# A change to a kernel

A Trainium2 kernel in raw Bass. Each change is traced through the code before it is run; then its result is given, and at the end why.

## The inputs

From the reference program:

~~~python
D_MODEL = 1024
BATCH = 1
SEQ = 256
DEPTH = 2
CHUNK = 64
Q_BLOCK = 128
PLE_DIM = 256
MLA_HEADS = 4
MLA_NOPE = 64
MLA_ROPE = 32
MLA_V = 64
MLA_Q_RANK = 192
MLA_KV_RANK = 128
ROPE_THETA = 10000.0
DIFF_HEADS = 4
DIFF_QK = 64
DIFF_V = 2 * DIFF_QK
SB_HEADS = 4
SB_D = 64
REL_BUCKETS = 32
REL_MAX_DIST = 128
N_EXPERTS = 16
N_GROUPS = 4
EXPERTS_PER_GROUP = N_EXPERTS // N_GROUPS
TOP_K = 2
D_EXPERT = 512
MLA_IN = MLA_Q_RANK + MLA_KV_RANK + MLA_ROPE
DIFF_IN = 2 * DIFF_HEADS * 2 * DIFF_QK + DIFF_HEADS * DIFF_V
SB_IN = 3 * SB_HEADS * SB_D
D_IN = MLA_IN + DIFF_IN + SB_IN
D_MIX = MLA_HEADS * MLA_V + DIFF_HEADS * DIFF_V + SB_HEADS * SB_D
DEEPNORM_ALPHA = (2 * DEPTH) ** 0.25
DEEPNORM_BETA = (8 * DEPTH) ** -0.25
EPS = 1e-5
NEG_INF = -1e30
N_META = 16
GRID_W = 64
BLOCK = 128
FRONT_PAD = BLOCK - N_META
EPS_2 = 1e-6
D_FF = 4 * D_MODEL
A_HEADS = 4
A_DK = 128
A_DV = 128
A_CHUNK = 64
A_CONV = 5
A_QKW = A_HEADS * A_DK
A_VW = A_HEADS * A_DV
B_HEADS = 8
B_KV = 2
def setup_inputs(seed=0):
    out = dict(first_inputs(seed))
    for name, value in second_inputs(seed + 1).items():
        if name != "x":
            out[name + "_2"] = value
    return out
def setup_inputs(seed=0):
    import zlib
    import numpy as np
    out = dict(_drawn_inputs(seed))
    spreads = {}
    factors = {'mla_q_norm': 8.0,
     'mla_kv_norm': 4.355,
     'attn_norm_g_2': 3.746,
     'a_out_norm_g_2': 6.909,
     'b_q_norm_g_2': 8.0,
     'b_k_norm_g_2': 8.0,
     'b_sink_2': 8.0,
     'c_q_norm_g_2': 8.0,
     'c_k_norm_g_2': 8.0}
    for name, (base, spread) in spreads.items():
        noise = np.random.default_rng([zlib.crc32(name.encode()), seed]).standard_normal(out[name].shape)
        drawn = base * np.exp(spread * noise) if base else spread * noise
        out[name] = __import__('jax').numpy.asarray(drawn.astype(out[name].dtype))
    for name, factor in factors.items():
        out[name] = (out[name] * factor).astype(out[name].dtype)
    return out
~~~

## The kernel

This version passes the check below. Parts that the changes do not touch are left out, as marked.

~~~python
import concourse.bass as bass
from concourse import mybir
from contextlib import ExitStack
import numpy as np
import math
F32 = mybir.dt.float32
F32R = mybir.dt.float32r
I32 = mybir.dt.int32
ALU = mybir.AluOpType
ACT = mybir.ActivationFunctionType
AX = mybir.AxisListType
P = 128
DM = 1024
KC = DM // P
S = 256
NT = S // P
# ... lines 17 to 49 left out
N_META, GRID_W, LEVELS = 16, 64, 7
HB = P // 2
BLOCKS = (slice(0, HB), slice(HB, P))
NT2 = NT + 1
LT = S + N_META
EPS2 = 1e-6
D_FF = 4 * DM
A_H, A_D, A_CONV = 4, 128, 5
A_W = A_H * A_D
NA = 3 * A_H
B_H, B_KV, B_HD, B_WIN = 8, 2, 64, 128
B_QW, B_KVW = B_H * B_HD, B_KV * B_HD
# ... lines 62 to 65 left out
BA = 4 * A_H
KVB = BA + 2 * B_KVW
TOKP = NT2 * P
def rows(t):
    return P if t < NT else N_META
def cols(t):
    return slice(t * P, t * P + rows(t))
def const_tables():
    parts, at, n = [], {}, 0
# ... lines 75 to 79 left out
        at[name] = (n, a.shape[1])
# ... lines 81 to 97 left out
    for lev in range(LEVELS):
# ... lines 99 to 112 left out
    meta = np.arange(N_META) - N_META
# ... lines 114 to 117 left out
    for name, fn in (("ax_cos", np.cos), ("ax_sin", np.sin)):
# ... lines 119 to 122 left out
CONST, CAT, CONST1, CONST2 = const_tables()
EDGE_BUCKETS = [b for b, _ in sorted(T5_EDGES, key=lambda x: x[1])]
NSLOT = 6
SLOT_W = 4096
def program(nc, A, out):
    ctx = ExitStack()
    with ctx:
# ... lines 130 to 133 left out
        def sb_pair(name, n):
            at = (nc.sbuf_base + 31) // 32 * 32
            return sb(name, n), nc.alloc_sbuf_tensor_at(name + "_r", [P, n], F32R, offset=at)
        ps = ctx.enter_context(nc.psum_tensor("ps", [P, 8, 512], F32))
        ring, ring_r = sb_pair("ring", NSLOT * SLOT_W)
# ... lines 139 to 142 left out
        ln_par = sb("ln_par", 2 * DM)
# ... lines 144 to 156 left out
        def C(name):
            a, n = CAT[name]
            if a < CONST1:
                return consts[:, a:a + n]
            return ln_par[:, a - CONST1:a - CONST1 + n] if a < CONST2 else bias_t[:, a - CONST2:a - CONST2 + n]
        ident = C("ident")
# ... lines 163 to 267 left out
        qkvF = view(3312, NA * TOKP, pat="p (c s) -> p c s", c=NA)
        tzT = view(7920, A_H * LT, pat="p (c s) -> p c s", c=A_H)
        tqb = view(9456, NT2 * B_QW, pat="p (t n) -> p t n", t=NT2)
        tkvb = view(10992, NT2 * KVB, pat="p (t n) -> p t n", t=NT2)
        cacc = view(11808, 8 * LT, pat="p (c s) -> p c s", c=8)
        ktok = view(0, NT2 * A_W, pat="p (t h d) -> p t h d", t=NT2, h=A_H)
        vtok = view(1536, NT2 * A_W, pat="p (t h d) -> p t h d", t=NT2, h=A_H)
        qp = y_t[:, 0:NT2 * B_QW].rearrange("p (t n) -> p t n", t=NT2)
        WORK2 = 2 * SLOT_W
        def work(a, n, **kw):
            v = ring[:, WORK2 + a:WORK2 + a + n]
            if kw:
                v = v.rearrange(kw.pop("pat"), **kw)
            return v
        def heads(v):
# ... lines 283 to 295 stand in the diff
        resid = [heads(work(11264 + d * 512, 512)) for d in range(2)]
        vnew = [heads(work(12288 + d * 512, 512)) for d in range(2)]
        kdec = [heads(work(13312 + d * 512, 512)) for d in range(2)]
        oacc = work(14336, NT2 * A_W, pat="p (t n) -> p t n", t=NT2)
        sq_w = work(3 * SLOT_W, NT2 * (B_QW + B_KVW), pat="p (h d) -> p h d", d=B_HD)
        wo32 = work(14336, 4 * LT, pat="p (k s) -> p k s", k=4)
        qpT = work(0, 4 * LT, pat="p (h s) -> p h s", h=4)
        kpT = work(1088, LT)
        w_prob = [work(a, 4 * LT, pat="p (h w) -> p h w", h=4) for a in (1408, 2496, 6656)]
        w_pT = [work(a, 3 * 512, pat="p (b h q) -> p b h q", b=3, h=4) for a in (3584, 5120)]
# ... lines 306 to 319 left out
        uT_lo = h_r[:, 0:KC * LT].rearrange("p (k s) -> p k s", s=LT)
# ... lines 321 to 329 left out
        yw_hi, yd_hi = (view(a, 4 * LT, of=arena_r, pat="p (k s) -> p k s", k=4) for a in (9456, 0))
# ... lines 331 to 352 left out
        gcl, egc, edec, egl = tiny2(48), tiny2(24), tiny2(24), tiny2(24)
# ... lines 354 to 372 left out
        uT_ev = sem("uT_ev")
        pad_zero = sem("pad_zero")
        ab_mm, ab_ev = sem("ab_mm"), sem("ab_ev")
        conv_done, conv_act, sq_ready = sem("conv_done"), sem("conv_act"), sem("sq_ready")
        l2_mm, l2_log, l2_inv, l2_done = sem("l2_mm"), sem("l2_log"), sem("l2_inv"), sem("l2_done")
        s_taken = sem("s_taken")
        tok_mm, tok_ev = sem("tok_mm"), sem("tok_ev")
        qn_ready, qT2_mm, qT2_ev = sem("qn_ready"), sem("qT2_mm"), sem("qT2_ev")
        decay_dve, decay_act, gc_mm = (sem(n) for n in ("decay_dve", "decay_act", "gc_mm"))
        kk_mm, row_in, row_mm, dec_arg, dec_exp, u_init, t_mm, t_ev = (sem(n) for n in (
            "kk_mm", "row_in", "row_mm", "dec_arg", "dec_exp", "u_init", "t_mm", "t_ev"))
        bt_ready, x_mm, x_ev, vw_mm, ut_ready = (sem(n) for n in ("bt_ready", "x_mm", "x_ev", "vw_mm", "ut_ready"))
# ... lines 385 to 389 left out
        uT_full, uT_hi_ev, sq_hi, sq_full = (sem(n) for n in ("uT_full", "uT_hi_ev", "sq_hi", "sq_full"))
# ... lines 391 to 416 left out
        s_mm, s_ready, s_exp = sem("s_mm"), sem("s_ready"), sem("s_exp")
# ... lines 418 to 440 left out
        AB_GROUPS = [(s, j, None, P) for s in range(3) for j in range(4)] \
            + [(s, None, t, n) for s, n in ((5, KVB), (3, B_QW)) for t in range(NT2)] \
            + [(4, j, None, P) for j in range(A_H)]
        NAB = len(AB_GROUPS)
        NAB_FIRST = NAB - 2
# ... lines 446 to 448 left out
        SPLIT = LT // 2
        AB_LAST = [max(i for i, g in enumerate(AB_GROUPS) if g[0] == s) + 1 for s in range(6)]
        C_GROUPS = [(0, t, C_QW) for t in range(NT2)] + [(4 + half, t, 512 * half) for t in range(NT) for half in range(2)]
# ... lines 452 to 463 stand in the diff
        S_BASE = [4 * DEPTH, 4 * DEPTH + 2 * len(ATT[0])]
        P_BASE = [NT * DEPTH, NT * DEPTH + len(ATT[0])]
        base2 = [slot_count(n, DEPTH) for n in range(NSLOT)]
# ... lines 467 to 531 left out
        def _(sp):
# ... lines 533 to 593 left out
            ab_cols = [0, A_W, 2 * A_W, 4 * A_W + BA, 3 * A_W]
            for i, c0 in enumerate(ab_cols):
                wait_last_experts(DEPTH - 1, i)
                sp.dma_start(slot(i, KC), cols_of("w_in_ab", c0, 512)).then_inc(slot_full[i], 16)
            wait_last_experts(DEPTH - 1, 5)
# ... lines 599 to 606 stand in the diff
                if n % 2 == 0:
                    src = A["w_ff1"][L].rearrange("(k p) n -> p k n", p=P)[:, :, bass.ds(j * 512, 512)]
# ... lines 609 to 652 left out
        def _(pool):
# ... lines 654 to 657 left out
        def _(pe):
            def mm(o, lhsT, rhs, a, z):
                return pe.matmul(o, lhsT, rhs, start=a, stop=z)
# ... lines 661 to 681 left out
            for l in range(DEPTH):
# ... lines 683 to 943 left out
                def turn(R, r, i, more):
                    def both(bank, x, n, j, chunks):
# ... lines 946 to 1005 left out
            def project_out(L):
                n = FF_N[L]
                for u in range(8):
                    q = OUT_Q[L][u % 4]
                    if u < 4:
                        pe.wait_ge(uT_ev, OUT_X[L][u])
# ... lines 1012 to 1035 left out
            def residual_in():
                for g in OUT_ORDER:
                    half, tk = g % 2, g // 2
                    pe.wait_ge(res_ev, KC * DEPTH)
                    if 4 + g == MS_BANK[3]:
# ... lines 1041 to 1047 stand in the diff
                    if which == 0:
                        r, (a, b, c) = tile_rows(t), SCORE_BANK
                        if i > 0:
                            pe.wait_ge(s_taken, GRP * (i - 1) + 3)
                        mm(ps[0:r, a, 0:LT], q(t, g, 0), k(g), True, True)
                        if i == 0:
                            pe.wait_ge(dec_arg, 2 * NT2 - 1)
# ... lines 1055 to 1061 left out
                    for hd in range(GRP):
                        if i > 0:
                            pe.wait_ge(s_taken, GRP * (base - ATT_BASE[0] + i - 1) + hd + 1)
                        ins = mm(ps[0:tile_rows(t), hd, 0:LT], q(t, g, hd), k(g), True, True)
                    ins.then_inc(s_mm, 1)
                def turn(i):
                    t, _ = steps[i]
# ... lines 1069 to 1071 left out
                    pe.wait_ge(p_ready, P_BASE[which] + i + 1)
# ... lines 1073 to 1091 left out
                if later_queries:
                    later_queries()
                if gates:
                    gates(0)
                for i in range(len(steps) + 2):
                    if i + 1 < len(steps):
# ... lines 1098 to 1103 stand in the diff
                        turn(i - 1)
                    if i > 1:
                        weigh(i - 2)
# ... lines 1107 to 1111 left out
            def decay_sums():
                pe.wait_ge(decay_dve, 2)
# ... lines 1114 to 1117 left out
            def decay_rows(n):
# ... lines 1119 to 1122 left out
                def gates(t, d):
# ... lines 1124 to 1127 left out
                row(0, *gates(t0, d0)).then_inc(row_mm, 1)
                if n > 0:
                    pe.wait_ge(dec_arg, 2 * n)
                row(1, beta3[:, t0, d0 * 4:d0 * 4 + 4], ident)
                row(2, beta3[:, t1, d1 * 4:d1 * 4 + 4], ident).then_inc(row_in, 1)
                pe.wait_ge(dec_exp, 2 * n + 1)
                row(0, *gates(t1, d1)).then_inc(row_mm, 1)
# ... lines 1135 to 1141 left out
            for i, (s, j, t, n) in enumerate(AB_GROUPS[:NAB_FIRST]):
# ... lines 1143 to 1155 left out
                ins.then_inc(ab_mm, 1)
# ... lines 1157 to 1163 left out
            pe.wait_ge(ab_ev, NAB_FIRST)
# ... lines 1165 to 1176 left out
            def gate_half(n):
                i, j = NAB_FIRST + n // 2, A_H - 2 + n // 2
                if n == 0:
                    pe.wait_ge(dec_arg, 2 * NT2)
                elif n == 2:
                    pe.wait_ge(ab_ev, i)
                w = ring[:, 4 * SLOT_W:5 * SLOT_W].rearrange("p (k n) -> p k n", k=KC)
                for k in range(KC // 2 * (n % 2), KC // 2 * (n % 2) + KC // 2):
# ... lines 1185 to 1215 stand in the diff
                            for r in BLOCKS:
                                ins = mm(ps[r, xb, c], BTC[u][r, hd, :], T_[u][r, hd, :], True, True)
                        else:
# ... lines 1219 to 1226 stand in the diff
                            for r in BLOCKS:
                                ins = mm(ps[r, xb, c], XC[u][r, hd, :], UC[u][r, hd, :], True, True)
# ... lines 1229 to 1265 stand in the diff
                pe.wait_ge(st_ready, i - 1)
                for hd in range(A_H):
                    mm(ps[:, d, hd * P:(hd + 1) * P], qkvF[:, A_H + hd, tc], state[d][:, hd, :], True, True)
                for hd in range(A_H):
                    ins = mm(ps[:, 2 + d, hd * P:(hd + 1) * P], qkvF[:, hd, tc], state[d][:, hd, :], True, True)
# ... lines 1271 to 1302 left out
            def feed_forward(L):
# ... lines 1304 to 1348 left out
                def step(j, d, first=False, last=False):
# ... lines 1350 to 1390 left out
            def later_queries():
# ... lines 1392 to 1401 left out
        def _(act):
            chain = [0]
            def link(ins):
                ins.then_inc(act_chain, 1)
                chain[0] += 1
                act.wait_ge(act_chain, chain[0])
            def copy(o, i, scale=1.0):
                return act.activation(o, i, ACT.Copy, scale=scale)
# ... lines 1410 to 1419 left out
            def load_ln(n):
                l, which = n // 2, n % 2 + 1
# ... lines 1422 to 1444 left out
            for l in range(DEPTH):
# ... lines 1446 to 1462 left out
                def sides(first, end):
                    a, _ = CAT["t5_step"]
# ... lines 1465 to 1670 left out
            def attend(which, probs, pTs, tile_rows, between=None):
                steps, base = ATT[which], ATT_BASE[which]
                def exps(i):
                    t, g = steps[i]
                    r = tile_rows(t)
                    act.wait_ge(s_ready, base + i + 1)
                    if which == 0:
                        act.activation(sk2[0:r, 4 * i:4 * i + 4], sk2[0:r, 4 * i:4 * i + 4], ACT.Exp)
                    for hd in range(GRP):
                        c = 4 * i + hd
                        ins = act.activation(probs[i % 3][0:r, hd, :], probs[i % 3][0:r, hd, :], ACT.Exp,
                                             bias=nm2[0:r, c:c + 1], accum_out=sm2[0:r, c:c + 1])
                    ins.then_inc(s_exp, 1)
                def outputs(i):
                    t, g = steps[i]
                    n = GRP if which else GRP // 2
                    c = n * g
                    act.wait_ge(o_mm, base + i + 1)
                    copy((wo32, uT)[which][:, c:c + n, cols(t)], ps[:, 7, 0:n * tile_rows(t)].rearrange("p (c s) -> p c s", c=n)).then_inc(o_ev, 1)
                    if which == 1:
                        act.wait_ge(o_ev, base + i + 1)
                        copy(yc_hi[:, c:c + n, cols(t)], uT[:, c:c + n, cols(t)]).then_inc(uT_hi_ev, 1)
                exps(0)
                for i, (t, g) in enumerate(steps):
                    r = tile_rows(t)
                    if i + 1 < len(steps):
                        exps(i + 1)
                    if which == 0 and i in (2, 4):
                        n = NAB_FIRST + i // 2 - 1
                        act.wait_ge(ab_mm, n + 1)
                        copy(tzT[:, A_H - 2 + i // 2 - 1, :], ps[:, Z_BANK, 0:LT]).then_inc(ab_ev, 1)
                    act.wait_ge(pT_mm, base + i + 1)
                    for b in range(NT2):
                        ins = copy(pTs[i % 2][0:rows(b), b, :, 0:r], heads(ps[0:rows(b), 4 + b, :])[:, :, 0:r])
                    ins.then_inc(pT_ev, 1)
                    if between:
                        between(i)
                    if i > 0:
                        outputs(i - 1)
                outputs(len(steps) - 1)
            def out_high(L, u):
                if u % 4 == 0:
                    act.wait_ge(slot_full[OUT_SLOT[L][u // 4]], OUT_FULL[L][u // 4])
                act.wait_ge(unit_used, OUT_UNITS[L] + u + 1)
                copy(OUT_HI[L][u], out_unit(ring, L, u)).then_inc(hi_ready, 1)
# ... lines 1716 to 1745 left out
            for i, (s, j, t, n) in enumerate(AB_GROUPS[:NAB_FIRST]):
# ... lines 1747 to 1759 left out
                ins.then_inc(ab_ev, 1)
                c = i - 2
                if 0 <= c < NA:
                    act.wait_ge(conv_done, c + 1)
                    act.activation(qkvF[:, c, 0:S], cacc[:, c % 8, N_META:LT], ACT.Silu)
                    act.activation(qkvF[:, c, S:LT], cacc[:, c % 8, 0:N_META], ACT.Silu).then_inc(conv_act, 1)
# ... lines 1766 to 1768 left out
                for n in range(c, c + 1) if c < 4 else range(2 * c - 4, 2 * c - 2):
                    if n >= 0:
                        act.activation(cacc[:, n, :], qkvF[:, n, 0:LT], ACT.Square).then_inc(sq_ready, 1)
# ... lines 1772 to 1781 left out
            for t in range(NT2):
                copy(qpT[:, :, cols(t)], heads(ps[:, 4 + t, :])[:, :, 0:rows(t)]).then_inc(qT2_ev, 1)
            copy(kpT, ps[:, 7, 0:LT]).then_inc(qT2_ev, 1)
            act.wait_ge(l2_log, 2 * A_H)
# ... lines 1786 to 1824 stand in the diff
                n = FF_N[L]
                def high_part(U, n, d, q, j):
# ... lines 1827 to 1830 left out
                    copy(ff_hi[n % HI_BUFS], ff_unit(ring, d, q)).then_inc(hi_ready, 1)
# ... lines 1832 to 1839 left out
                if L == 0:
                    for t in range(NT2):
                        act.wait_ge(yT_ev, 4 * DEPTH + t + 1)
                        copy(yd_hi[:, :, cols(t)], uT[:, 0:A_H, cols(t)]).then_inc(uT_hi_ev, 1)
# ... lines 1844 to 1853 left out
                for c in range(KC):
                    act.wait_ge(uT_full, KC * (2 * L + 1) + c + 1)
                    copy(uT_hi[:, c, 0:n], uT[:, c, 0:n]).then_inc(uT_hi_ev, 1)
# ... lines 1857 to 1861 left out
                def step(j, d, first=False, last=False):
# ... lines 1863 to 1894 left out
        def _(dve):
            chain = [0]
            def link(ins):
                ins.then_inc(dve_chain, 1)
                chain[0] += 1
                dve.wait_ge(dve_chain, chain[0])
            def tt(o, a, b, op):
                return dve.tensor_tensor(o, a, b, op)
# ... lines 1903 to 1955 left out
            for l in range(DEPTH):
# ... lines 1957 to 2210 left out
                def select(col, r):
                    a, _ = CAT["iota"]
# ... lines 2213 to 2282 left out
            def attend(which, probs, tile_rows, between=None):
                steps, base = ATT[which], ATT_BASE[which]
# ... lines 2285 to 2392 left out
            dve.tensor_copy(tB[:, 0:1], g_t[:, 0:1]).then_inc(decay_dve, 1)
            dve.wait_ge(gc_mm, 1)
            link(dve.tensor_copy(gcl, ps[:, 3, 0:48]))
            tt(edec, gcl[:, 24:48], gcl[:, 0:24], ALU.subtract).then_inc(decay_dve, 1)
            def decays(n):
                for i, (t, d) in enumerate(DEC_PAIRS[n]):
# ... lines 2399 to 2401 left out
                    tt(DECB[t][d], DEC[t][d], heads(ps[:, 1 + i, :]), ALU.mult).then_inc(dec_arg, 1)
            decays(0)
            dve.wait_ge(ab_ev, 4 * 3 + 2 * NT2)
            link(ts(gqs[:, 0:B_HD], p_bq, B_HD ** -0.5, None, ALU.mult))
            w_q, w_k = [], []
            for t in range(NT2):
# ... lines 2408 to 2411 left out
                x = tkvb[:, t, BA:BA + B_KVW].rearrange("p (h d) -> p h d", d=B_HD)
# ... lines 2413 to 2415 left out
            decays(1)
            decays(2)
            def delta_inputs(i):
# ... lines 2419 to 2495 stand in the diff
            def first_residual(i):
                s, d, t = SCAN[i]
                tt(resid[d], vtok[:, t, :, :], per_head(beta_t, i), ALU.mult).then_inc(r_ready, 1)
            def next_residual(i):
                s, d, t = SCAN[i]
                dve.wait_ge(ks_mm, i - 1)
                link(tt(resid[d], heads(ps[:, d, :]), per_head(egc, i), ALU.mult))
# ... lines 2503 to 2518 left out
            def step_out(i):
# ... lines 2520 to 2522 left out
                if s == 0:
                    dve.tensor_copy(state[d], heads(ps[:, d, :])).then_inc(st_ready, 1)
                    link(dve.tensor_copy(O, heads(ps[:, 6 + d, :])))
                    return
                if s == 1:
                    tt(state[d], state[d], heads(ps[:, d, :]), ALU.add).then_inc(st_ready, 1)
                link(tt(O, O, heads(ps[:, 6 + d, :]), ALU.add))
            first_residual(0)
            first_residual(1)
# ... lines 2532 to 2537 stand in the diff
            decayed_keys(2)
            next_residual(3)
# ... lines 2540 to 2545 stand in the diff
            next_residual(5)
            from_state(4, False)
# ... lines 2548 to 2553 left out
            def low_of_delta(t):
                dve.wait_ge(uT_hi_ev, 1 + t + 1)
                tt(uT_lo[:, 0:A_H, cols(t)], uT[:, 0:A_H, cols(t)], yd_hi[:, :, cols(t)].bitcast(F32), ALU.subtract).then_inc(uT_ev, 1)
            for t in range(NT2):
                dve.wait_ge(yT_mm, t + 1)
                tt(uT[:, 0:A_H, cols(t)], ps[:, 2 * t, 0:A_H * rows(t)].rearrange("p (c s) -> p c s", c=A_H), tzT[:, :, cols(t)], ALU.mult).then_inc(yT_ev, 1)
# ... lines 2560 to 2562 left out
            def feed_forward(L):
# ... lines 2564 to 2568 left out
                def low_part(U, n, d, q):
                    dve.wait_ge(hi_ready, U + 1)
                    tt(ff_unit(ring_r, d, q), ff_unit(ring, d, q), ff_hi[n % HI_BUFS].bitcast(F32), ALU.subtract).then_inc(lo_ready, 1)
                def squares_of_relu(j, d):
# ... lines 2573 to 2576 left out
                    tt(fh_lo[d][:, :, 0:FF_N[L]], fh[d][:, :, 0:FF_N[L]], fh_hi[d][:, :, 0:FF_N[L]].bitcast(F32), ALU.subtract).then_inc(f1_ev, 4)
# ... lines 2578 to 2609 left out
                def step(j, d, first=False, last=False):
# ... lines 2611 to 2703 left out
~~~

## The check

Each version is built for the chip and then run in the instruction-level simulator with its race detector on. The run must end, and the outputs must be finite and agree with the reference within bounds. A version can fail by a data race, a semaphore race, a deadlock, NaN or inf, wrong values, a read of memory that it has not written, or a refusal by the build. The simulator fills memory that was never written with NaN and refuses most reads of bytes that still belong to an earlier tile.

## Change 1, to the kernel above

~~~diff
--- before.py
+++ after.py
@@ -283,13 +283,15 @@
             return v.rearrange("p (h d) -> p h d", h=4)
         U_ = [[heads(work((2 * t + d) * 512, 512)) for d in range(2)] for t in range(NT2)]
         QKT = [[heads(work(3072 + (2 * t + d) * 512, 512)) for d in range(2)] for t in range(NT2)]
-        X_ = [heads(work(7168 + u * 2048, 512)) for u in range(4)]
-        BT = [heads(work(7680 + u * 2048, 512)) for u in range(4)]
-        at_space = [work(6144 + u * 2048, 512) for u in range(4)] + [ring[:, 6144 + d * 512:6144 + (d + 1) * 512] for d in range(2)]
-        t_space = [work(6656 + u * 2048, 512) for u in range(4)] + [ring[:, 7168 + d * 512:7168 + (d + 1) * 512] for d in range(2)]
-        ATD, ATO = ([heads(v[:, a:a + 256]) for v in at_space] for a in (0, 256))
-        T_, UC = ([heads(v[:, a:a + 256]) for v in t_space] for a in (0, 256))
-        XC, BTC = ([heads(work(a + u * 2048, 256)) for u in (0, 1, 2, 3, 2, 3)] for a in (7168, 7680))
+        X_ = [heads(work(7168, 512))]
+        BT = [heads(work(7680 + u * 2048, 512)) for u in range(2)]
+        UNIT_AT = [(16, 17, 18, 0, 1, 2), (19, 20, 21, 3, 4, 5), (6, 7, 8, 9, 10, 11), (12, 13, 14, 15, 22, 23)]
+        ATD, UC, BTC, ATO, T_, XC = ([heads(work(8192 + 256 * UNIT_AT[u][i], 256)) for u in range(4)] for i in range(6))
+        NM = N_META
+        ATM, TM, UCM, XCM, BTM = (work(6144 + i * 8 * NM, 8 * NM)[0:NM, :].rearrange("p (d h n) -> p d h n", d=2, h=4) for i in range(5))
+        PSM_KK, PSM_KQ, PSM_X, PSM_V = 0, 64, 128, 256
+        def meta_rows(v):
+            return v.rearrange("p (d h s) -> p d h s", d=2, h=4)[0:NM, :, :, 0:NM]
         DEC = [[heads(ring[:, (2 * t + d) * 512:(2 * t + d + 1) * 512]) for d in range(2)] for t in range(NT2)]
         DECB = [[heads(ring[:, 3072 + (2 * t + d) * 512:3072 + (2 * t + d + 1) * 512]) for d in range(2)] for t in range(NT2)]
         state = [heads(work(10240 + d * 512, 512)) for d in range(2)]
@@ -452,12 +454,15 @@
         NCG = len(C_GROUPS)
         PREP = (2, 0, 1)
         DEC_PAIRS = [[(t, 0), (t, 1)] for t in PREP]
-        META_LEVELS = 4
-        FACTOR_UNITS = ((4, 5), (0, 1), (2, 3))
-        def group_units(chunks):
-            if len(chunks) == 1:
-                return [(chunks[0], d, 4 + d, d, 6 + d) for d in range(2)]
-            return [(t, d, 2 * i + d, 2 * i + d, 4 + 2 * i + d) for i, t in enumerate(chunks) for d in range(2)]
+        INV_UNITS = [(u // 2, u % 2, u) for u in range(4)]
+        META_AT = {3: 1, 4: 2, 5: 3}
+        COUPLED, META_INIT, QKT_DONE = 5, 6, 7
+        ZEROED, META_TURNED = 4 + 6, 4 + 6 + 1
+        def before_level(lev):
+            return 4 * (lev - 1) + sum(m < lev for m in META_AT)
+        def bt_before(lev):
+            return 4 * (lev - 1) + (lev >= 3) + (lev >= 5)
+        INV_ALL = before_level(LEVELS)
         SCAN = [(s, d, ((2, 0, 1), (1, 0, 2))[d][s]) for s in range(3) for d in range(2)]
         ATT = [[(t, g) for t in range(NT2) for g in range(B_KV)], [(t, g) for t in range(NT) for g in range(C_KV)]]
         ATT_BASE = [4 * DEPTH, 4 * DEPTH + len(ATT[0])]
@@ -599,8 +604,7 @@
             w5 = ring[:, 5 * SLOT_W:5 * SLOT_W + KC * KVB].rearrange("p (k n) -> p k n", n=KVB)
             sp.dma_start(w5[:, :, 0:BA], cols_of("w_in_ab", 4 * A_W, BA)).then_inc(slot_full[5], 16)
             sp.dma_start(w5[:, :, BA:KVB], cols_of("w_in_ab", 4 * A_W + BA + B_QW, 2 * B_KVW)).then_inc(slot_full[5], 16)
-            sp.wait_ge(u_init, 2 * NT2)
-            sp.wait_ge(ut_ready, 2 * (META_LEVELS - 1))
+            sp.wait_ge(u_init, QKT_DONE)
             for half in range(2):
                 sp.dma_start(slot(half, KC), cols_of("w_out_ab", half * 512, 512)).then_inc(slot_full[half], 16)
             def ff_load(L, j, n, d):
@@ -1041,7 +1045,7 @@
                         pe.wait_ge(rs_ready, 2 * DEPTH)
                     for c in range(4):
                         mm(ps[:, 4 + g, c * P:(c + 1) * P], R[:, 4 * half + c, cols(tk)], ident, c == 0, False)
-            def attend(which, q, k, v, probs, pTs, kvw, tile_rows, later_queries=None, gates=None):
+            def attend(which, q, k, v, probs, pTs, kvw, tile_rows, later_queries=None, gates=None, before_turn=None):
                 steps, base = ATT[which], ATT_BASE[which]
                 def score(i):
                     t, g = steps[i]
@@ -1098,6 +1102,8 @@
                         if later_queries and i == 1:
                             pe.wait_ge(qT2_ev, 4 + 6)
                         score(i + 1)
+                    if before_turn:
+                        before_turn(i - len(steps) + 1)
                     if gates and i in (3, 4, 5):
                         gates(i - 2)
                     if 0 < i <= len(steps):
@@ -1185,31 +1191,75 @@
                     ins = mm(ps[:, Z_BANK, 0:LT], w[:, k, j * P:(j + 1) * P], uT[:, k, :], k == 0, k == KC - 1)
                 if n % 2:
                     ins.then_inc(ab_mm, 1)
+            def key_products(bank, t, q):
+                tc = slice(t * P, (t + 1) * P)
+                for hd in range(A_H):
+                    ins = mm(ps[:, bank, hd * P:(hd + 1) * P], qkvF[:, A_H + hd, tc], qkvF[:, A_H * (1 - q) + hd, tc], True, True)
+                ins.then_inc(kk_mm, 1)
+            def first_keys(i):
+                if i == 0:
+                    pe.wait_ge(l2_done, 2 * A_H)
+                    pe.wait_ge(s_ready, ATT_BASE[1])
+                    key_products(0, 0, 0)
+                elif i == 1:
+                    key_products(1, 1, 0)
             attend(0, lambda t, g, hd: qpT[64 * g:64 * g + 64, hd, cols(t)], lambda g: kpT[64 * g:64 * g + 64, :],
-                   lambda b, g: tkvb[0:rows(b), b, BA + B_KVW + g * B_HD:BA + B_KVW + (g + 1) * B_HD], w_prob, w_pT, B_HD, rows, gates=gate_half)
-            def key_products(ti):
-                tc = slice(PREP[ti] * P, (PREP[ti] + 1) * P)
-                for hd in range(A_H):
-                    mm(ps[:, 2 * ti, hd * P:(hd + 1) * P], qkvF[:, A_H + hd, tc], qkvF[:, A_H + hd, tc], True, True)
-                for hd in range(A_H):
-                    ins = mm(ps[:, 2 * ti + 1, hd * P:(hd + 1) * P], qkvF[:, A_H + hd, tc], qkvF[:, hd, tc], True, True)
-                ins.then_inc(kk_mm, 1)
-            def turn_factors(ti):
-                for d in range(2):
-                    pe.wait_ge(u_init, 2 * ti + d + 1)
+                   lambda b, g: tkvb[0:rows(b), b, BA + B_KVW + g * B_HD:BA + B_KVW + (g + 1) * B_HD], w_prob, w_pT, B_HD, rows, gates=gate_half,
+                   before_turn=first_keys)
+            def turn_factors(units):
+                for t, d, u in units:
+                    pe.wait_ge(u_init, u + 1)
                     for hd in range(A_H):
                         for r in BLOCKS:
-                            ins = mm(ps[r, (6, 2, 4)[ti] + d, hd * HB:(hd + 1) * HB], UC[FACTOR_UNITS[ti][d]][r, hd, :], ident[r, r], True, True)
+                            ins = mm(ps[r, 4 + u, hd * HB:(hd + 1) * HB], UC[u][r, hd, :], ident[r, r], True, True)
                     ins.then_inc(t_mm, 1)
-            def inverse_level(units, lev, levels, step, turned):
-                for i, (t, d, u, xb, wb) in enumerate(units):
-                    n = step + i
+            def each_meta(fn):
+                for d in range(2):
+                    for hd in range(A_H):
+                        ins = fn(d, hd, (d * A_H + hd) * NM)
+                return ins
+            def meta_products():
+                tc = slice(NT * P, NT * P + NM)
+                pe.wait_ge(u_init, COUPLED)
+                for q, at in ((0, PSM_KK), (1, PSM_KQ)):
+                    for hd in range(A_H):
+                        ins = mm(ps[0:NM, 0, at + hd * NM:at + (hd + 1) * NM], qkvF[:, A_H + hd, tc], qkvF[:, A_H * (1 - q) + hd, tc], True, True)
+                ins.then_inc(kk_mm, 1)
+            def turn_meta():
+                pe.wait_ge(u_init, META_INIT)
+                each_meta(lambda d, hd, c: mm(ps[0:NM, 0, PSM_X + c:PSM_X + c + NM], UCM[:, d, hd, :], ident[0:NM, 0:NM], True, True)).then_inc(t_mm, 1)
+            def meta_couplings(lev):
+                pe.wait_ge(bt_ready, {3: 9, 4: 18, 5: 23}[lev])
+                pe.wait_ge(t_ev, META_TURNED)
+                if lev > 3:
+                    pe.wait_ge(ut_ready, before_level(lev))
+                each_meta(lambda d, hd, c: mm(ps[0:NM, 0, PSM_X + c:PSM_X + c + NM], BTM[:, d, hd, :], TM[:, d, hd, :], True, True)).then_inc(x_mm, 1)
+            def meta_updates(lev):
+                pe.wait_ge(x_ev, before_level(lev) + 5)
+                ins = each_meta(lambda d, hd, c: mm(ps[0:NM, 0, PSM_V + c:PSM_V + c + NM], XCM[:, d, hd, :], UCM[:, d, hd, :], True, True))
+                if META_AT[lev] < 3:
+                    ins = each_meta(lambda d, hd, c: mm(ps[0:NM, 0, PSM_X + c:PSM_X + c + NM], UCM[:, d, hd, :], XCM[:, d, hd, :], True, True))
+                ins.then_inc(vw_mm, 1)
+            def tokens_of(n):
+                if n == 0:
+                    pe.wait_ge(u_init, QKT_DONE)
+                if n >= 2:
+                    pe.wait_ge(tok_ev, n - 1)
+                t, part = n // 2, n % 2
+                for hd in range(A_H):
+                    ins = pe.transpose(ps[:, 1 + 2 * part, hd * P:(hd + 1) * P], qkvF[:, (1 + part) * A_H + hd, t * P:(t + 1) * P], ident)
+                ins.then_inc(tok_mm, 1)
+            def inverse_level(lev):
+                for i, (t, d, u) in enumerate(INV_UNITS):
+                    xb = 4 + u
+                    if lev == 1 and i in (0, 2):
+                        turn_factors(INV_UNITS[i:i + 2])
                     if lev < LEVELS - 1:
-                        pe.wait_ge(bt_ready, n + 1)
+                        pe.wait_ge(bt_ready, bt_before(lev) + i + 1)
                     if lev == 1:
-                        pe.wait_ge(t_ev, turned)
+                        pe.wait_ge(t_ev, i + 1)
                     else:
-                        pe.wait_ge(ut_ready, n - len(units) + 1)
+                        pe.wait_ge(ut_ready, before_level(lev - 1) + i + 1)
                     for hd in range(A_H):
                         c = slice(hd * HB, (hd + 1) * HB)
                         if lev < LEVELS - 1:
@@ -1219,8 +1269,17 @@
                             near, far = BLOCKS[d], BLOCKS[1 - d]
                             ins = mm(ps[far, xb, c], ATO[u][near, hd, :], T_[u][near, hd, :], True, True)
                     ins.then_inc(x_mm, 1)
-                for i, (t, d, u, xb, wb) in enumerate(units):
-                    pe.wait_ge(x_ev, step + i + 1)
+                if lev == 1:
+                    pe.wait_ge(ab_ev, NAB)
+                    key_products(2, 0, 1)
+                if lev == 2:
+                    turn_meta()
+                if lev in META_AT:
+                    meta_couplings(lev)
+                    tokens_of(2 * lev - 6)
+                for i, (t, d, u) in enumerate(INV_UNITS):
+                    xb = 4 + u
+                    pe.wait_ge(x_ev, before_level(lev) + i + 1)
                     for hd in range(A_H):
                         c = slice(256 + hd * HB, 256 + (hd + 1) * HB)
                         if lev < LEVELS - 1:
@@ -1229,37 +1288,23 @@
                         else:
                             near, far = BLOCKS[d], BLOCKS[1 - d]
                             ins = mm(ps[near, xb, c], XC[u][far, hd, :], U_[t][d][far, hd, far], True, True)
-                    if lev < levels - 1:
+                    if lev < LEVELS - 1:
                         for hd in range(A_H):
                             for r in BLOCKS:
-                                ins = mm(ps[r, wb, hd * HB:(hd + 1) * HB], UC[u][r, hd, :], XC[u][r, hd, :], True, True)
+                                ins = mm(ps[r, xb, hd * HB:(hd + 1) * HB], UC[u][r, hd, :], XC[u][r, hd, :], True, True)
                     ins.then_inc(vw_mm, 1)
-            pe.wait_ge(l2_done, 2 * A_H)
-            pe.wait_ge(s_ready, ATT_BASE[1])
-            key_products(0)
-            key_products(1)
+                if lev == 1:
+                    key_products(3, 1, 1)
+                    meta_products()
+                if lev in META_AT:
+                    meta_updates(lev)
+                    tokens_of(2 * lev - 5)
             pe.wait_ge(pT_ev, ATT_BASE[1])
             pe.wait_ge(o_ev, ATT_BASE[1])
-            for t in range(NT2):
-                for part in range(2):
-                    n = 2 * t + part
-                    if n >= 4:
-                        pe.wait_ge(tok_ev, n - 3)
-                    for hd in range(A_H):
-                        ins = pe.transpose(ps[:, 4 + n % 4, hd * P:(hd + 1) * P], qkvF[:, (1 + part) * A_H + hd, t * P:(t + 1) * P], ident)
-                    ins.then_inc(tok_mm, 1)
-            pe.wait_ge(tok_ev, 6)
-            key_products(2)
-            meta, both = group_units((2,)), group_units((0, 1))
-            turn_factors(0)
-            inverse_level(meta, 1, META_LEVELS, 0, 2)
-            turn_factors(1)
-            inverse_level(meta, 2, META_LEVELS, 2, 2)
-            turn_factors(2)
-            inverse_level(meta, 3, META_LEVELS, 4, 2)
             for lev in range(1, LEVELS):
-                inverse_level(both, lev, LEVELS, 6 + 4 * (lev - 1), 6)
-            pe.wait_ge(ut_ready, 6 + 4 * (LEVELS - 1))
+                inverse_level(lev)
+            pe.wait_ge(ut_ready, INV_ALL)
+            pe.wait_ge(t_ev, ZEROED)
             def with_state(i):
                 s, d, t = SCAN[i]
                 tc = slice(t * P, (t + 1) * P)
@@ -1786,39 +1831,56 @@
             act.activation(cacc[:, :, :], cacc[:, :, :], ACT.Exp, scale=-0.5).then_inc(l2_inv, 1)
             attend(0, w_prob, w_pT, rows)
             act.wait_ge(o_ev, ATT_BASE[1])
-            copy(yw_hi, wo32).then_inc(uT_hi_ev, 1)
-            for n in range(6):
+            def factors_out(units):
+                for t, d, u in units:
+                    act.wait_ge(t_mm, u + 1)
+                    copy(T_[u], heads(ps[:, 4 + u, 0:256])).then_inc(t_ev, 1)
+            def level_out(units, lev):
+                for t, d, u in units:
+                    act.wait_ge(x_mm, before_level(lev) + u + 1)
+                    r = slice(0, P) if lev < LEVELS - 1 else BLOCKS[1 - d]
+                    copy(XC[u][r], heads(ps[r, 4 + u, 0:256])).then_inc(x_ev, 1)
+            def meta_out(to):
+                return copy(to.rearrange("p d h n -> p (d h) n"), ps[0:NM, 0, PSM_X:PSM_X + 8 * NM].rearrange("p (e n) -> p e n", n=NM))
+            def tokens_out(n):
                 act.wait_ge(tok_mm, n + 1)
-                copy((ktok, vtok)[n % 2][:, n // 2, :, :], heads(ps[:, 4 + n % 4, :])).then_inc(tok_ev, 1)
-            act.wait_ge(decay_dve, 3)
-            act.activation(egc, gcl[:, 0:24], ACT.Exp)
-            act.activation(egl, gcl[:, 24:48], ACT.Exp)
-            act.activation(edec, edec, ACT.Exp).then_inc(decay_act, 1)
-            def factors_out(ti, units):
-                for d, u in enumerate(units):
-                    act.wait_ge(t_mm, 2 * ti + d + 1)
-                    copy(T_[u], heads(ps[:, (6, 2, 4)[ti] + d, 0:256])).then_inc(t_ev, 1)
-            def level_out(units, step, lev):
-                for i, (_, d, u, xb, _) in enumerate(units):
-                    act.wait_ge(x_mm, step + i + 1)
-                    r = slice(0, P) if lev < LEVELS - 1 else BLOCKS[1 - d]
-                    copy(XC[u][r], heads(ps[r, xb, 0:256])).then_inc(x_ev, 1)
-            meta, both = group_units((2,)), group_units((0, 1))
-            factors_out(0, FACTOR_UNITS[0])
-            level_out(meta, 0, 1)
-            factors_out(1, FACTOR_UNITS[1])
-            level_out(meta, 2, 2)
-            factors_out(2, FACTOR_UNITS[2])
-            level_out(meta, 4, 3)
-            for lev in range(1, LEVELS):
-                level_out(both, 6 + 4 * (lev - 1), lev)
-                if lev >= 3:
-                    out_high(0, lev - 3)
+                copy((ktok, vtok)[n % 2][:, n // 2, :, :], heads(ps[:, 1 + 2 * (n % 2), :])).then_inc(tok_ev, 1)
+            def empty_blocks():
+                none = C("chunk_mask")[:, P:2 * P]
+                for v in (work(2048, 1024), work(5120, 1024)):
+                    copy(v.rearrange("p (e s) -> p e s", s=P), none.unsqueeze(1).to_broadcast([P, 8, P])).then_inc(t_ev, 1)
+                for t, d, u in INV_UNITS:
+                    near, far = BLOCKS[d], BLOCKS[1 - d]
+                    copy(U_[t][d][far, :, near], none[far, 0:HB].unsqueeze(1).to_broadcast([HB, A_H, HB])).then_inc(t_ev, 1)
+            factors_out(INV_UNITS[0:2])
+            level_out(INV_UNITS[0:2], 1)
+            factors_out(INV_UNITS[2:4])
+            level_out(INV_UNITS[2:4], 1)
+            empty_blocks()
+            for lev in range(2, LEVELS):
+                level_out(INV_UNITS, lev)
+                if lev == 2:
+                    act.wait_ge(t_mm, 5)
+                    meta_out(TM).then_inc(t_ev, 1)
+                    copy(yw_hi, wo32).then_inc(uT_hi_ev, 1)
+                    act.wait_ge(decay_dve, 3)
+                    act.activation(egc, gcl[:, 0:24], ACT.Exp)
+                    act.activation(egl, gcl[:, 24:48], ACT.Exp)
+                    act.activation(edec, edec, ACT.Exp).then_inc(decay_act, 1)
+                if lev in META_AT:
+                    act.wait_ge(x_mm, before_level(lev) + 5)
+                    meta_out(XCM).then_inc(x_ev, 1)
+                    tokens_out(2 * lev - 6)
+                    tokens_out(2 * lev - 5)
+                if lev >= 5:
+                    out_high(0, lev - 5)
             act.wait_ge(ab_ev, NAB)
             act.activation(tzT, tzT, ACT.Silu).then_inc(z_silu, 1)
             for i, (s, d, t) in enumerate(SCAN):
                 act.wait_ge(vn_mm, i + 1)
                 copy(vnew[d], heads(ps[:, 4 + d, :])).then_inc(vn_ev, 1)
+                if i in (1, 3):
+                    out_high(0, 2 + i // 2)
             log_exp_table()
             root_of_squares(0, NT2 * A_H)
             def feed_forward(L):
@@ -2419,77 +2481,111 @@
                 dve.wait_ge(l2_inv, 1)
                 for c in range(2 * i, min(2 * i + 2, 2 * A_H)):
                     stt(qkvF[:, c, 0:LT], qkvF[:, c, 0:LT], A_D ** -0.5 if c < A_H else 1.0, cacc[:, c, :], ALU.mult, ALU.mult).then_inc(l2_done, 1)
-            attend(0, w_prob, rows, delta_inputs)
             def level_mask(lev, d):
                 return C(f"level{lev}_{'fwd' if d == 0 else 'bwd'}").unsqueeze(1).to_broadcast([P, A_H, HB])
             def out_low(L, u):
                 dve.wait_ge(hi_ready, OUT_UNITS[L] + u + 1)
                 tt(out_unit(ring_r, L, u), out_unit(ring, L, u), OUT_HI[L][u].bitcast(F32), ALU.subtract).then_inc(lo_ready, 1)
-            def factors(ti, units):
-                t = PREP[ti]
-                dve.wait_ge(kk_mm, ti + 1)
-                kk = heads(ps[:, 2 * ti, :])
-                for d, u in enumerate(units):
+            def factors(t):
+                dve.wait_ge(kk_mm, t + 1)
+                kk = heads(ps[:, t, :])
+                units = INV_UNITS[2 * t:2 * t + 2]
+                for _, d, u in units:
                     for r in BLOCKS:
-                        tt(ATD[u][r], DECB[t][d][r, :, r], kk[r, :, r], ALU.mult)
-                    if t < NT:
-                        near, far = BLOCKS[d], BLOCKS[1 - d]
-                        tt(ATO[u][near], DECB[t][d][near, :, far], kk[near, :, far], ALU.mult)
-                    ins = tt(QKT[t][d], DEC[t][d], heads(ps[:, 2 * ti + 1, :]), ALU.mult)
+                        ins = tt(ATD[u][r], DECB[t][d][r, :, r], kk[r, :, r], ALU.mult)
                 link(ins)
-                for d, u in enumerate(units):
+                for _, d, u in units:
                     ins = tt(UC[u], ATD[u], level_mask(0, d), ALU.mult)
                 link(ins)
-                for d, u in enumerate(units):
+                for _, d, u in units:
                     tt(UC[u], eye_pair, UC[u], ALU.subtract).then_inc(u_init, 1)
-            def empty_blocks():
-                for t in range(NT2):
-                    for d in range(2):
-                        near, far = BLOCKS[d], BLOCKS[1 - d]
-                        dve.memset(U_[t][d][far, :, near], 0.0)
-                        if t == NT:
-                            dve.memset(U_[t][d][near, :, far], 0.0)
-            def block_factors(units, lev):
-                for _, d, u, _, _ in units:
-                    tt(BTC[u], ATD[u], level_mask(lev, d), ALU.mult).then_inc(bt_ready, 1)
-            def level_sums(units, lev, levels, step):
-                for i, (t, d, u, xb, wb) in enumerate(units):
+                for _, d, u in units:
+                    block_factor(d, u, 1)
+            def block_factor(d, u, lev):
+                tt(BTC[u], ATD[u], level_mask(lev, d), ALU.mult).then_inc(bt_ready, 1)
+            def beside_attention(i):
+                delta_inputs(i)
+                if i == len(ATT[0]) - 2:
+                    dve.wait_ge(dec_arg, 2 * NT2)
+                    factors(0)
+                elif i == len(ATT[0]) - 1:
+                    dve.wait_ge(ab_mm, NAB)
+                    factors(1)
+            attend(0, w_prob, rows, beside_attention)
+            def couplings():
+                for t, d, u in INV_UNITS:
+                    near, far = BLOCKS[d], BLOCKS[1 - d]
+                    ins = tt(ATO[u][near], DECB[t][d][near, :, far], heads(ps[:, t, :])[near, :, far], ALU.mult)
+                ins.then_inc(u_init, 1)
+            def meta_mask(lev):
+                a, _ = CAT[f"level{lev}_fwd"]
+                m = ln_par[0:NM, a - CONST1:a - CONST1 + 2 * HB].rearrange("p (d n) -> p d n", d=2)[:, :, 0:NM]
+                return m.unsqueeze(2).to_broadcast([NM, 2, A_H, NM])
+            def meta_ps(at):
+                return ps[0:NM, 0, at:at + 8 * NM].rearrange("p (d h n) -> p d h n", d=2, h=4)
+            def meta_product(at):
+                return ps[0:NM, 0, at:at + 4 * NM].rearrange("p (h n) -> p h n", h=4).unsqueeze(1).to_broadcast([NM, 2, A_H, NM])
+            def meta_factors():
+                dve.wait_ge(kk_mm, 5)
+                link(tt(ATM, meta_rows(ring[:, 5120:6144]), meta_product(PSM_KK), ALU.mult))
+                dve.wait_ge(t_ev, ZEROED)
+                tt(meta_rows(work(5120, 1024)), meta_rows(ring[:, 2048:3072]), meta_product(PSM_KQ), ALU.mult)
+                tt(BTM, ATM, meta_mask(1), ALU.mult).then_inc(bt_ready, 1)
+                link(tt(UCM, ATM, meta_mask(0), ALU.mult))
+                eye_m = ident[0:NM, 0:NM].unsqueeze(1).to_broadcast([NM, 8, NM])
+                u = UCM.rearrange("p d h n -> p (d h) n")
+                tt(u, eye_m, u, ALU.subtract).then_inc(u_init, 1)
+            def meta_sums(lev):
+                m = META_AT[lev]
+                dve.wait_ge(vw_mm, before_level(lev) + 5)
+                if m < 3:
+                    tt(BTM, ATM, meta_mask(m + 1), ALU.mult).then_inc(bt_ready, 1)
+                    tt(TM, TM, meta_ps(PSM_X), ALU.subtract)
+                    tt(UCM, UCM, meta_ps(PSM_V), ALU.subtract).then_inc(ut_ready, 1)
+                else:
+                    tt(meta_rows(work(2048, 1024)), UCM, meta_ps(PSM_V), ALU.subtract).then_inc(ut_ready, 1)
+            def decayed_queries(t):
+                dve.wait_ge(kk_mm, t + 3)
+                for d in range(2):
+                    ins = tt(QKT[t][d], DEC[t][d], heads(ps[:, 2 + t, :]), ALU.mult)
+                return ins
+            def level_sums(lev):
+                for t, d, u in INV_UNITS:
                     if lev > 1:
-                        dve.wait_ge(ut_ready, step + i + 1 - len(units))
-                    dve.wait_ge(vw_mm, step + i + 1)
-                    v = heads(ps[:, xb, 256:512])
-                    if lev < levels - 1:
-                        tt(T_[u], T_[u], heads(ps[:, wb, 0:256]), ALU.subtract)
+                        dve.wait_ge(ut_ready, before_level(lev - 1) + u + 1)
+                    dve.wait_ge(vw_mm, before_level(lev) + u + 1)
+                    v, w = heads(ps[:, 4 + u, 256:512]), heads(ps[:, 4 + u, 0:256])
+                    near, far = BLOCKS[d], BLOCKS[1 - d]
                     if lev == LEVELS - 1:
-                        near, far = BLOCKS[d], BLOCKS[1 - d]
                         ts(U_[t][d][near, :, far], v[near], -1.0, None, ALU.mult).then_inc(ut_ready, 1)
-                    elif lev == min(levels - 1, LEVELS - 2):
-                        tt(U_[t][d][BLOCKS[0], :, BLOCKS[0]], UC[u][BLOCKS[0]], v[BLOCKS[0]], ALU.subtract)
-                        tt(U_[t][d][BLOCKS[1], :, BLOCKS[1]], UC[u][BLOCKS[1]], v[BLOCKS[1]], ALU.subtract).then_inc(ut_ready, 1)
+                        continue
+                    tt(T_[u], T_[u], w, ALU.subtract)
+                    if lev == LEVELS - 2:
+                        for r in BLOCKS:
+                            ins = tt(U_[t][d][r, :, r], UC[u][r], v[r], ALU.subtract)
+                        ins.then_inc(ut_ready, 1)
                     else:
                         tt(UC[u], UC[u], v, ALU.subtract).then_inc(ut_ready, 1)
-                    if lev < levels - 1 and lev < LEVELS - 2:
-                        block_factors(units[i:i + 1], lev + 1)
-            meta, both = group_units((2,)), group_units((0, 1))
-            dve.wait_ge(dec_arg, 2 * NT2)
-            factors(0, FACTOR_UNITS[0])
-            block_factors(meta, 1)
-            factors(1, FACTOR_UNITS[1])
-            level_sums(meta, 1, META_LEVELS, 0)
-            empty_blocks()
-            factors(2, FACTOR_UNITS[2])
-            level_sums(meta, 2, META_LEVELS, 2)
-            level_sums(meta, 3, META_LEVELS, 4)
-            block_factors(both, 1)
-            for lev in range(1, LEVELS):
-                if lev == 1:
-                    dve.wait_ge(uT_hi_ev, 1)
-                    dve.wait_ge(ab_mm, NAB)
-                    tt(uT_lo[:, A_H:KC, :], wo32, yw_hi.bitcast(F32), ALU.subtract).then_inc(uT_ev, 1)
-                elif lev >= 4:
-                    out_low(0, lev - 4)
-                level_sums(both, lev, LEVELS, 6 + 4 * (lev - 1))
-            dve.wait_ge(ut_ready, 6 + 4 * (LEVELS - 1))
+                        block_factor(d, u, lev + 1)
+            couplings()
+            level_sums(1)
+            meta_factors()
+            decayed_queries(0)
+            level_sums(2)
+            decayed_queries(1).then_inc(u_init, 1)
+            level_sums(3)
+            meta_sums(3)
+            dve.wait_ge(uT_hi_ev, 1)
+            dve.wait_ge(ab_mm, NAB)
+            tt(uT_lo[:, A_H:KC, :], wo32, yw_hi.bitcast(F32), ALU.subtract).then_inc(uT_ev, 1)
+            level_sums(4)
+            meta_sums(4)
+            level_sums(5)
+            meta_sums(5)
+            out_low(0, 0)
+            level_sums(6)
+            dve.wait_ge(ut_ready, INV_ALL)
+            dve.wait_ge(tok_ev, 6)
             def per_head(x, i):
                 s, d, t = SCAN[i]
                 return x[:, t * 8 + d * 4:t * 8 + d * 4 + 4].unsqueeze(2).to_broadcast(shape4)
@@ -2532,6 +2628,7 @@
             dve.wait_ge(decay_act, 2)
             decayed_keys(0)
             decayed_keys(1)
+            out_low(0, 1)
             step_out(0)
             step_out(1)
             next_residual(2)
@@ -2540,6 +2637,7 @@
             decayed_keys(3)
             from_state(2, True)
             from_state(3, False)
+            out_low(0, 2)
             step_out(2)
             step_out(3)
             next_residual(4)
~~~

### Trace

1. The hunks, in order.
   - Layout: `UNIT_AT` places six 256-wide tiles per unit at `work(8192+256k)`. New meta tiles start at `work(6144)`. `X_` shrinks to 1 and `BT` to 2.
   - Counts: `before_level`, `bt_before`, `INV_ALL`, `ZEROED`, `META_TURNED`.
   - SP: the `w_out_ab` loads wait only `u_init` 7.
   - PE: `before_turn`, early key products in banks 0/1, four-unit levels in banks 4..7, meta work in bank 0, token transposes in banks 1/3.
   - ACT: factor, level, meta and token copies, zero blocks, later `out_high`.
   - DVE: `factors` inside attention, `couplings`, meta tiles, `decayed_queries`, later `out_low`.

2. Unit tiles: does any land on live bytes? Indices 0..23 are all distinct and cover work 8192..14336. Slot 4 (the z weights read by `gate_half`) is work 8192..12288, k 0..15. During attention `factors(0)` writes ATD, UC, BTC of units 0 and 1: k 16,17,18,19,20,21, work 12288..13824, outside slot 4. Units 2 and 3 use k 6..8 and 12..14, inside slot 4, but `dve.wait_ge(ab_mm, NAB)` stands before `factors(1)`. ATO and T_ of units 0/1 (k 0,1,3,4) are written after that: `couplings` follows on DVE, and T_ follows `t_mm`, issued by PE after the gates. The slot 4 suspicion closes. `sq_w` also covers 12288..14208; it belongs to the query norms before the attention, and its lines are left out.

3. Scan tiles: state is k 8..11, resid 12..15, vnew 16..19, kdec 20..23. DVE waits `ut_ready, INV_ALL` before `first_residual`; the last `ut_ready` follows the level 6 `vw_mm`, hence PE's last reads. Meta tiles occupy work 6144..6784, over w_pT[1] and w_prob[2]. ATM's first write follows level 1's `vw_mm`, and PE had waited `pT_ev` and `o_ev` at `ATT_BASE[1]`. No live reader remains.

4. Level counts. x_mm, x_ev, vw_mm and ut_ready each get 4 per level plus 1 at levels 3, 4, 5. `before_level` gives 0, 4, 8, 13, 18, 23 and INV_ALL 27. Meta at level 3 is number 13 = 8+5; at 5 it is 23. These match on PE, ACT and DVE, since the meta item always follows the four units.

5. bt_ready: `factors` gives 1..4, `level_sums(1)` 5..8, `meta_factors` 9, `level_sums(2)` 10..13, `level_sums(3)` 14..17, `meta_sums(3)` 18, `level_sums(4)` 19..22, `meta_sums(4)` 23. `bt_before` gives 0, 4, 9, 13, 18 for levels 1..5, and the meta waits are 9, 18, 23. All agree. Level 5 makes no block factor, as `block_factor` sits in the `else`; level 6 reads ATO.

6. t_ev: four factor copies, two large zero copies, four zero blocks, so 10 = ZEROED; TM is 11 = META_TURNED. u_init: 4 units, couplings 5, meta 6, `decayed_queries(1)` 7. kk_mm: 1, 2 in attention, 3, 4 in level 1, meta 5. `factors(t)` waits t+1 and `decayed_queries` t+3, matching banks t and 2+t.

7. Early key products against the scores and gates: which bank is Z? `score` takes banks a, then b and c after `dec_arg` 5, while the gates wait `dec_arg` 6, and `decays` reads banks 1 and 2. So bank 2 is the natural Z bank and 0, 1, 3 the score banks. Banks 0/1 are written after `s_ready, ATT_BASE[1]`. Bank 2 is written after `ab_ev, NAB`, which closes ACT's Z copy. Bank 3 follows the same `s_ready`.

8. Could `beside_attention(4)` wait for ever? It needs kk_mm 1, which PE issues at i=5 after all six s_ready and eight l2_done. `delta_inputs(0..3)` gives eight. If DVE's sixth s_ready precedes its `between(4)`, PE reaches it before `turn(4)`. That loop of DVE's `attend` is left out; ACT's loop does `exps(i + 1)` before step i's work, which fits scores running one step ahead. `factors(1)` needs kk_mm 2, issued at i=6 before `turn(5)`, so it does not need a p_ready from after `between(5)`.

9. Inversion cycles. PE level 1: units 0/1 turn, x; units 2/3 turn, x; ACT interleaves identically. Then vw, `key_products(3)`, and `meta_products` on u_init 5, which `couplings` gives before any vw. DVE then needs kk_mm 5 and t_ev 10; ACT gives the latter after level 1's x_mm 4. PE's `turn_meta` at level 2 waits u_init 6, available. At level 3 `tokens_of(0)` waits u_init 7, which needs only level 2's vw_mm. `tokens_out(1)` on ACT waits for PE's `tokens_of(1)`, after `meta_updates(3)`, whose x_ev 13 ACT has already posted. No cycle.

10. Banks. Bank 0 meta: `turn_meta` follows DVE's reads (u_init 6); `meta_couplings(3)` follows ACT's read (t_ev 11); updates follow x_ev; level 4 follows ut_ready 13, level 5 ut_ready 18. The Trainium skill's PSUM page makes same-bank, same-quadrant access by two engines an error; each pair here has a wait between. Banks 1/3 for tokens: u_init 7 covers couplings and `decayed_queries(1)`, later rounds use tok_ev n-1. Banks 4..7: W overwrites X after x_ev, and the next X follows ut_ready. Every product is start and stop, so cleared bits harm no accumulation.

11. Same-engine Vector reads: that skill's Vector page says the drain does not protect them. ATD, UC and ATM use `link`. UCM and TM updates at levels 4 and 5 follow vw_mm, which PE posted after ut_ready of the previous meta step. Unit tiles have an explicit self-wait on ut_ready.

12. U_ and QKT zeros: work 2048..3072 and 5120..6144 are zeroed by ACT after `factors_out`, so after all weighs. DVE's meta write waits ZEROED, as does PE before the scan. The meta U has zero rather than identity past row 16; is that harmful? Padding tokens carry zero keys and values if `pad_zero` holds, so products vanish either way. Whether `chunk_mask` columns P:2P are zero is in left-out lines; nothing printed contradicts it.

13. Weights: DEC and DECB occupy ring 0..6144, slots 0/1. Their last reader is `decayed_queries(1)`, which posts u_init 7. `out_high` now runs 0, 1 at levels 5, 6 and 2, 3 at scan steps 1, 3; `out_low` keeps order 0, 1, 2 and each hi copy precedes without depending on it. OUT_HI was live in the old levels, whose tiles spanned the same work range, so the new layout adds no overlap there.

14. Operands: the meta shapes are [16,2,4,16] or [16,8,16], at most three free dims, at most one PSUM input each, GpSimd unused. Matmul operands start at partition 0 with 16 rows. Legal.

15. The riskiest new access is DVE's factor work inside attention, closed by `ab_mm, NAB` for slot 4 and by `s_ready` for the banks. The remaining doubt is the left-out attention loop and the mask columns. No printed line gives a fault, so the forecast is a pass.

Verdict before the run: it passes the check (chance of passing: 80 in 100).

### Result

The version passed the check. It also gave the right result on a Trainium2 chip.

## Why change 1 passed

A near version failed with a data race:

~~~text
PsumBankConflict: PSUM bank conflict (core 0): PE WRITE(ps) and the earlier DVE READ(ps) both use PSUM bank 0, partitions 0-31, and nothing orders them: the earlier instruction is DVE instruction #1088 and engine PE is only synchronized with DVE instructions through #1085.
Prior Instruction I-10262 : DVE TensorTensor wait:S[t_ev]>=11 out=[dt.float32@ring_set+13312:[[24576, 16], [128, 8], [1, 16]]] in=[dt.float32@ring_set+2048:[[24576, 16], [128, 8], [1, 16]], dt.float32@ps_set+64:[[4096, 16], [0, 2], [1, 64]]] op=AluOpType.mult  update:S[u_init]++1
[cut]
~~~

From that version to this one (the hunks that bear on the fault; one other is left out):

~~~diff
--- before.py
+++ after.py
@@ -458,7 +458,7 @@
         META_AT = {3: 1, 4: 2, 5: 3}
         COUPLED, META_INIT, QKT_DONE = 5, 6, 7
-        ZEROED = 5 + 6
+        ZEROED, META_TURNED = 4 + 6, 4 + 6 + 1
         def before_level(lev):
-            return 4 * (lev - 1) + max(0, lev - 3)
+            return 4 * (lev - 1) + sum(m < lev for m in META_AT)
         def bt_before(lev):
             return 4 * (lev - 1) + (lev >= 3) + (lev >= 5)
@@ -1231,5 +1231,5 @@
             def meta_couplings(lev):
                 pe.wait_ge(bt_ready, {3: 9, 4: 18, 5: 23}[lev])
-                pe.wait_ge(t_ev, 5)
+                pe.wait_ge(t_ev, META_TURNED)
                 if lev > 3:
                     pe.wait_ge(ut_ready, before_level(lev))
@@ -1857,9 +1857,5 @@
             factors_out(INV_UNITS[2:4])
             level_out(INV_UNITS[2:4], 1)
-            copy(yw_hi, wo32).then_inc(uT_hi_ev, 1)
-            act.wait_ge(decay_dve, 3)
-            act.activation(egc, gcl[:, 0:24], ACT.Exp)
-            act.activation(egl, gcl[:, 24:48], ACT.Exp)
-            act.activation(edec, edec, ACT.Exp).then_inc(decay_act, 1)
+            empty_blocks()
             for lev in range(2, LEVELS):
                 level_out(INV_UNITS, lev)
@@ -1867,5 +1863,9 @@
                     act.wait_ge(t_mm, 5)
                     meta_out(TM).then_inc(t_ev, 1)
-                    empty_blocks()
+                    copy(yw_hi, wo32).then_inc(uT_hi_ev, 1)
+                    act.wait_ge(decay_dve, 3)
+                    act.activation(egc, gcl[:, 0:24], ACT.Exp)
+                    act.activation(egl, gcl[:, 24:48], ACT.Exp)
+                    act.activation(edec, edec, ACT.Exp).then_inc(decay_act, 1)
                 if lev in META_AT:
                     act.wait_ge(x_mm, before_level(lev) + 5)
@@ -2529,4 +2529,6 @@
                 dve.wait_ge(kk_mm, 5)
                 link(tt(ATM, meta_rows(ring[:, 5120:6144]), meta_product(PSM_KK), ALU.mult))
+                dve.wait_ge(t_ev, ZEROED)
+                tt(meta_rows(work(5120, 1024)), meta_rows(ring[:, 2048:3072]), meta_product(PSM_KQ), ALU.mult)
                 tt(BTM, ATM, meta_mask(1), ALU.mult).then_inc(bt_ready, 1)
                 link(tt(UCM, ATM, meta_mask(0), ALU.mult))
@@ -2549,7 +2550,4 @@
                     ins = tt(QKT[t][d], DEC[t][d], heads(ps[:, 2 + t, :]), ALU.mult)
                 return ins
-            def meta_queries():
-                dve.wait_ge(t_ev, ZEROED)
-                return tt(meta_rows(work(5120, 1024)), meta_rows(ring[:, 2048:3072]), meta_product(PSM_KQ), ALU.mult)
             def level_sums(lev):
                 for t, d, u in INV_UNITS:
@@ -2575,6 +2573,5 @@
             decayed_queries(0)
             level_sums(2)
-            decayed_queries(1)
-            meta_queries().then_inc(u_init, 1)
+            decayed_queries(1).then_inc(u_init, 1)
             level_sums(3)
             meta_sums(3)
~~~

The tightest place is PSUM bank 0, where the meta key products, turn, couplings and updates share partitions 0-15. DVE's read of `meta_product(PSM_KQ)` must end before PE writes bank 0 again. Here it stands in `meta_factors`, ahead of the instruction that raises `u_init` to 6, and `turn_meta` begins with `pe.wait_ge(u_init, META_INIT)`.

In the near version that read was `meta_queries`, after `decayed_queries(1)`, and raised `u_init` to 7. The message names it: output 13312 is `work(5120, 1024)`, input ps+64 is `PSM_KQ`, and its wait `t_ev` 11 is the old `ZEROED`. PE was synchronised only through #1085, likely the last level 2 block factor, reached through `bt_ready` 13. The PE write is not named; likely it is `meta_couplings(3)`, which waits `bt_ready` 9 and `t_ev` 5, never `u_init` 7. The PSUM skill page makes two engines on one bank and quadrant a collision even at different columns.

Moving the read required `empty_blocks` to move ahead too: with the zero copies still after `meta_out(TM)`, `meta_factors` would wait for a `t_ev` that needs its own `u_init` 6. By count (not run), the near `INV_ALL` was also 28 against 27 posts; this version has 27.

The trace in hindsight. The forecast was right. Step 10 decided it: "`turn_meta` follows DVE's reads (u_init 6)". Steps 4, 6 and 9 hold, with 27, 10, 11 and 7 recounted.
Step 11 is false in "UCM and TM updates at levels 4 and 5": they occur at levels 3 and 4, and level 5 writes only the meta U.
Step 14 is false in "Matmul operands start at partition 0 with 16 rows": `meta_products` contracts all 128 partitions, with 16 columns.
Step 7's Z bank is a guess. Step 8 (DVE's attention loop), step 12 (mask columns, padding) and step 13 (`OUT_HI` place) rest on left-out lines. The pass settles their results for this run in the simulator, and the right result on the chip supports them there.

To carry over. When several small products share one PSUM bank, check that every DVE read of the bank precedes the increment on which the next PE write there waits, whichever columns each touches.
